# A change to a kernel

A Trainium2 kernel in Tile. Each change is traced through the code before it is run; then its result is given, and at the end why.

## The inputs

From the reference program:

~~~python
D_MODEL = 1024
BATCH = 1
SEQ = 2048
DEPTH = 1
MIX_WIDTH = D_MODEL
ATT_WIDTH = MIX_WIDTH // 2
POOL_WIDTH = MIX_WIDTH - ATT_WIDTH
HEAD_DIM = 64
N_Q_HEADS = ATT_WIDTH // HEAD_DIM
N_KV_HEADS = 2
Q_PER_KV = N_Q_HEADS // N_KV_HEADS
KV_WIDTH = N_KV_HEADS * HEAD_DIM
Q_BLOCK = 128
GRID_W = 64
AXIS_ROPE_DIM = HEAD_DIM // 2
ROPE_THETA = 10000.0
POOL_WINDOWS = (2, 4, 8, 16)
N_POOL_GROUPS = len(POOL_WINDOWS)
POOL_GROUP_DIM = POOL_WIDTH // N_POOL_GROUPS
IN_PROJ_WIDTH = ATT_WIDTH + 2 * KV_WIDTH + POOL_WIDTH
D_FF = 2816
CONV_W = 3
N_MOD = 6
EPS = 1e-6
kernel_name = "hybrid_gqa_pool_convffn_adaln_block"
_drawn_inputs = setup_inputs
def setup_inputs(seed: int = 0) -> dict:
    key = jax.random.key(seed)
    ks = jax.random.split(key, 16)
    f32 = jnp.float32
    nrm = lambda k, shape, s: jax.random.normal(k, shape, f32) * s
    return {
        "x": nrm(ks[0], (BATCH, SEQ, D_MODEL), 1.0),
        "c": nrm(ks[1], (BATCH, D_MODEL), 1.0),
        "w_ada": nrm(ks[2], (DEPTH, D_MODEL, N_MOD * D_MODEL), 0.5 * D_MODEL ** -0.5),
        "b_ada": nrm(ks[3], (DEPTH, N_MOD * D_MODEL), 0.01),
        "norm1_g": 1.0 + nrm(ks[4], (DEPTH, D_MODEL), 0.02),
        "w_in": nrm(ks[5], (DEPTH, D_MODEL, IN_PROJ_WIDTH), D_MODEL ** -0.5),
        "q_norm_g": 1.0 + nrm(ks[6], (DEPTH, HEAD_DIM), 0.02),
        "k_norm_g": 1.0 + nrm(ks[7], (DEPTH, HEAD_DIM), 0.02),
        "w_pool": nrm(ks[8], (DEPTH, N_POOL_GROUPS, POOL_GROUP_DIM, POOL_GROUP_DIM), POOL_GROUP_DIM ** -0.5),
        "pool_scale": 1.0 + nrm(ks[9], (DEPTH, POOL_WIDTH), 0.1),
        "w_out": nrm(ks[10], (DEPTH, MIX_WIDTH, D_MODEL), MIX_WIDTH ** -0.5),
        "norm2_g": 1.0 + nrm(ks[11], (DEPTH, D_MODEL), 0.02),
        "w_up": nrm(ks[12], (DEPTH, D_MODEL, 2 * D_FF), D_MODEL ** -0.5),
        "conv_w": nrm(ks[13], (DEPTH, CONV_W, 2 * D_FF), CONV_W ** -0.5),
        "conv_b": nrm(ks[14], (DEPTH, 2 * D_FF), 0.01),
        "w_down": nrm(ks[15], (DEPTH, D_FF, D_MODEL), D_FF ** -0.5),
    }
def setup_inputs(seed=0):
    import zlib
    import numpy as np
    out = dict(_drawn_inputs(seed))
    spreads = {}
    factors = {'b_ada': 5.252,
     'norm1_g': 8.0,
     'q_norm_g': 8.0,
     'k_norm_g': 8.0,
     'pool_scale': 2.97,
     'norm2_g': 8.0,
     'conv_b': 34.441}
    for name, (base, spread) in spreads.items():
        noise = np.random.default_rng([zlib.crc32(name.encode()), seed]).standard_normal(out[name].shape)
        drawn = base * np.exp(spread * noise) if base else spread * noise
        out[name] = __import__('jax').numpy.asarray(drawn.astype(out[name].dtype))
    for name, factor in factors.items():
        out[name] = (out[name] * factor).astype(out[name].dtype)
    return out
~~~

## The kernel

This version passes the check below. Parts that the changes do not touch are left out, as marked.

~~~python
from contextlib import ExitStack
import numpy as np
import concourse.bass as bass
import concourse.tile as tile
from concourse import mybir
from concourse.masks import make_identity
from concourse._compat import with_exitstack
F32 = mybir.dt.float32
F32R = mybir.dt.float32r
BF16 = mybir.dt.bfloat16
AF = mybir.ActivationFunctionType
ALU = mybir.AluOpType
AX = mybir.AxisListType
PSUM = bass.MemoryType.PSUM
P = 128
T = 2048
D = 1024
KD = D // P
NH = 8
HD = 64
NKV = 2
NG = 4
D_FF = 2816
NF = D_FF // P
EPS = 1e-6
BT = 256
NB = T // BT
QC = 512
NC = T // QC
NKT = T // P
HT = 1024
SL = 342
def step(gen, n=1):
    for _ in range(n):
        try:
            next(gen)
        except StopIteration:
            return False
    return True
def drain(gen):
    for _ in gen:
        pass
@with_exitstack
def hybrid_block(ctx: ExitStack, tc: tile.TileContext, x, c, w_ada, b_ada, norm1_g, w_in,
# ... lines 45 to 47 left out
    V, S, G, PE, SP = nc.vector, nc.scalar, nc.gpsimd, nc.tensor, nc.sync
# ... lines 49 to 54 left out
    def rows(v):
        return v.rearrange("(a p) -> a p", p=P)
# ... lines 57 to 60 left out
    g_scr = tc.dram_tile([P, D], F32, name="g_scr")
    wo_scr = tc.dram_tile([2, D, D], F32, name="wo_scr")
    x1_scr = tc.dram_tile([T, D], F32, name="x1_scr")
    h2_scr = tc.dram_tile([KD, P, T], F32, name="h2_scr")
    r_scr = tc.dram_tile([NH * NC, 2, 1, QC], F32, name="r_scr")
    const = ctx.enter_context(tc.tile_pool(name="const", bufs=1))
    ident = const.tile([P, P], F32, name="ident")
    make_identity(nc, ident)
    identr = const.tile([P, P], F32R, name="identr")
    V.tensor_copy(out=identr, in_=ident)
    ones = const.tile([P, P], F32, name="ones")
    G.memset(ones, 1.0)
    onesz = const.tile([P, 192], F32, name="onesz")
    G.memset(onesz, 0.0)
    G.memset(onesz[:, 64:128], 1.0)
    onesr = const.tile([P, 192], F32R, name="onesr")
    V.tensor_copy(out=onesr, in_=onesz)
    mhalf = const.tile([P, 16], F32, name="mhalf")
    G.memset(mhalf, -0.5)
    cols = const.tile([P, 256], F32, name="cols")
    mod_c = const.tile([P, 4, KD], F32, name="mod_c")
    CC, CB, CN1, CN2, CPS, CCB, CW = 0, 8, 56, 64, 72, 76, 128
    def wcol(tap, j):
        n = tap * 44 + j
        return cols[:, CW + n:CW + n + 1] if n < 128 else cols[:, 120 + n - 128:121 + n - 128]
    def rstd_of(pool, ss, n, inv):
        r = pool.tile([P, n], F32, tag=f"rstd{n}", name="rstd", bufs=2)
        G.tensor_scalar(out=r, in0=ss, scalar1=inv, scalar2=EPS, op0=ALU.mult, op1=ALU.add)
        G.tensor_tensor(out=r, in0=r, in1=mhalf[:, 0:n], op=ALU.pow)
        return r
    with tc.tile_pool(name="p1", bufs=1) as p1, \
            tc.tile_pool(name="ps1", bufs=1, space=PSUM) as ps1:
        wi_hi, wi_lo = ([p1.tile([P, KD, n], F32R, name=f"wi_{nm}{n}") for n in (768, 512)]
                        for nm in ("hi", "lo"))
        def wcols(w, c0, n):
            return w[0][:, :, c0:c0 + n] if c0 < 768 else w[1][:, :, c0 - 768:c0 - 768 + n]
        rows_c = p1.tile([P, 2, BT], F32, tag="hf", name="rows_c", bufs=2)[0:8, 0, 0:P]
        SP.dma_start(out=rows_c, in_=rows(c[0]))
        tpc = ps1.tile([P, 512], F32, tag="tp", name="tpcc", bufs=2)
        PE.transpose(out=tpc[:, 0:8], in_=rows_c, identity=ident[0:8, 0:8])
        cact = const.tile([P, KD], F32, name="cact")
        S.activation(out=cact, in_=tpc[:, 0:8], func=AF.Silu)
        rows_a = p1.tile([P, P], F32, tag="rows", name="rows_a", bufs=2)
        G.memset(rows_a, 0.0)
        SP.dma_start(out=rows_a[8:56], in_=rows(b_ada))
        SP.dma_start(out=rows_a[56:64], in_=rows(norm1_g))
        SP.dma_start(out=rows_a[64:72], in_=rows(norm2_g))
        SP.dma_start(out=rows_a[72:76], in_=rows(pool_scale))
        SP.dma_start(out=rows_a[76:120], in_=rows(conv_b))
        cw = conv_w.rearrange("w (a p) -> (w a) p", p=P)
        SP.dma_start(out=rows_a[120:124], in_=cw[128:132])
        rows_b = p1.tile([P, P], F32, tag="rows", name="rows_b", bufs=2)
        SP.dma_start(out=rows_b, in_=cw[0:128])
        tp = ps1.tile([P, 512], F32, tag="tp", name="tpc", bufs=2)
        PE.transpose(out=tp[:, 0:128], in_=rows_a, identity=ident)
        PE.transpose(out=tp[:, 128:256], in_=rows_b, identity=ident)
        V.tensor_copy(out=cols, in_=tp[:, 0:256])
        g10 = p1.tile([P, 10, HD], F32, name="g10")
        qkrow = p1.tile([P, P], F32, tag="rows", name="qkrow", bufs=2)[0:1, :]
        SP.dma_start(out=qkrow[:, 0:64], in_=q_norm_g.unsqueeze(0))
        SP.dma_start(out=qkrow[:, 64:128], in_=k_norm_g.unsqueeze(0))
        gq = ps1.tile([P, 512], F32, tag="tp", name="gq", bufs=2)
# ... lines 123 to 125 left out
        def big(tag):
            t = p1.tile([P, KD, BT], F32R, tag=tag, name=f"big_{tag}", bufs=2).bitcast(F32)
            t = t.rearrange("p k t -> p (k t)")
            return [t[:, 0:D], t[:, D:2 * D]]
        def small(tag, shape, dtype=F32R, bufs=1):
            t = p1.tile(shape, dtype, tag=tag, name=f"small_{tag}", bufs=bufs)
            if dtype is F32R:
                t = t.bitcast(F32)
            if len(shape) == 3:
                t = t.rearrange("p a b -> p (a b)")
            elif len(shape) == 4:
                t = t.rearrange("p a b c -> p (a b c)")
            return t[:, 0:D]
        BG = V
        def gen_acc(sec, acc, stage, ahead=2, eng=V):
            was = []
            def load(k):
                if k < KD:
                    was.append(stage())
                    SP.dma_start(out=was[k], in_=w_ada[k * P:(k + 1) * P, sec * D:(sec + 1) * D])
# ... lines 146 to 157 left out
        def mod_col(sec, slot, acc):
            ps = ps1.tile([P, 512], F32, tag="pu", name=f"mc{sec}", bufs=2)
            for j in range(KD):
                PE.matmul(ps[:, j:j + 1], acc[:, j * P:(j + 1) * P], ones[:, 0:1], start=True, stop=True)
            tc.keep_in_program_order(
                V.tensor_tensor(out=mod_c[:, slot], in0=ps[:, 0:KD],
                                in1=cols[:, CB + 8 * sec:CB + 8 * sec + 8], op=ALU.add))
        def mod_scale(slot, cn):
            V.scalar_tensor_tensor(out=mod_c[:, slot], in0=mod_c[:, slot], scalar=1.0,
                                   in1=cols[:, cn:cn + 8], op0=ALU.add, op1=ALU.mult)
        def new_acc(sec):
            return p1.tile([P, D], F32, tag="macc", name=f"macc{sec}", bufs=1)
        def stage():
            return p1.tile([P, D], F32, tag="stage", name="stage", bufs=2)
        def gen_col(sec, slot, cn=None):
            acc = new_acc(sec)
            yield from gen_acc(sec, acc, stage, eng=BG)
            for _ in range(4):
                yield
            mod_col(sec, slot, acc)
            if cn is not None:
                mod_scale(slot, cn)
            yield
        def gen_row(sec, slot):
# ... lines 182 to 187 left out
            for n in range(2):
                ps = ps1.tile([P, 512], F32, tag="pu", name=f"mr{sec}_{n}", bufs=2)
# ... lines 190 to 198 left out
            for i, k in enumerate(ks):
# ... lines 200 to 206 left out
                wh = p1.tile([P, D], F32R, tag="woh", name=f"woh{k}", bufs=1)
# ... lines 208 to 213 left out
        def gen_h(b):
            xns = []
            for t in range(2):
                tok = b * BT + t * P
                xt = p1.tile([P, D], F32, tag="xt", name=f"xt{tok}", bufs=3)
                SP.dma_start(out=xt, in_=x[tok:tok + P])
                junk = p1.tile([P, D], BF16, tag="junk", name=f"junk{tok}", bufs=1)
                ss = p1.tile([P, 1], F32, tag="ss", name=f"ss{tok}", bufs=2)
# ... lines 222 to 226 left out
            h_hi = p1.tile([P, KD, BT], F32R, tag="h_hi", name=f"h_hi{b}", bufs=2)
            h_lo = p1.tile([P, KD, BT], F32R, tag="h_lo", name=f"h_lo{b}", bufs=2)
            hts[b] = (h_hi, h_lo)
            for kp in range(KD // 2):
                tp = ps1.tile([P, 2, BT], F32, tag="tp", name=f"tp{b}_{kp}", bufs=2)
                hf = p1.tile([P, 2, BT], F32, tag="hf", name=f"hf{b}_{kp}", bufs=2)
# ... lines 233 to 250 left out
        def stage_a():
            it[0] += 1
            return bufs_a[(it[0] - 1) % len(bufs_a)]
# ... lines 254 to 272 left out
        wp_hi = p1.tile([P, NG, P], F32R, name="wp_hi")
        wp_lo = p1.tile([P, NG, P], F32R, name="wp_lo")
        wps = stage()[:, 0:NG * P].rearrange("p (g d) -> p g d", g=NG)
        SP.dma_start(out=wps, in_=w_pool.rearrange("g c d -> c g d"))
        S.copy(out=wp_hi, in_=wps)
        V.tensor_tensor(out=wp_lo, in0=wps, in1=wp_hi.bitcast(F32), op=ALU.subtract)
        edge = p1.tile([P, NG, 16], F32, name="edge")
# ... lines 280 to 287 left out
        UW = BT + 24
        RB = 0
        prev_u = [None] * NG
        def gen_u(b, us):
            h_hi, h_lo = hts[b]
            last = b == NB - 1
            for g in range(NG):
                u = p1.tile([P, UW], F32, tag=f"u{g}", name=f"u{b}_{g}", bufs=2 + g // 2)
# ... lines 296 to 301 left out
                ps = ps1.tile([P, 512], F32, tag="pu", name=f"pu{b}_{g}", bufs=2)
# ... lines 303 to 312 left out
        def gen_qkv(b, t, chains):
# ... lines 314 to 316 left out
            pa = ps1.tile([P, 512], F32, tag="pq", name=f"pa{tok}", bufs=3)
            pb = ps1.tile([P, 512], F32, tag="pq", name=f"pb{tok}", bufs=3)
# ... lines 319 to 325 left out
            raw = p1.tile([P, 10, HD], F32, tag="raw", name=f"raw{tok}", bufs=2)
# ... lines 327 to 329 left out
            vst = p1.tile([P, NKV, P], F32R, tag="vst", name=f"vst{tok}", bufs=2)
# ... lines 331 to 337 left out
            cs_t = p1.tile([P, 2, HD], F32, tag="rope", name=f"rope{tok}", bufs=2)
            SP.dma_start(out=cs_t, in_=rope[tok:tok + P])
            chains.append((b, tok, raw, cs_t))
        def gen_rope(b, tok, raw, cs_t, res):
            E = V if b >= RB else G
            t1 = p1.tile([P, 10, HD], F32, tag="t1", name=f"t1{tok}", bufs=1)
# ... lines 344 to 346 left out
            ss = p1.tile([P, 10], F32, tag="ss10", name=f"ss10{tok}", bufs=2)
# ... lines 348 to 365 left out
            khl = p1.tile([P, NKV, 4, HD], F32R, tag="khl", name=f"khl{tok}", bufs=1)
# ... lines 367 to 372 left out
            qhl = p1.tile([P, NH, 2, HD], F32R, tag="qhl", name=f"qhl{tok}", bufs=1)
# ... lines 374 to 378 left out
        def gen_tr(tok, qhl, khl):
            for _ in range(4):
                yield
            tr = ps1.tile([P, 4, P], F32R, tag="tr", name=f"trk{tok}", bufs=1)
# ... lines 383 to 388 left out
            kst = p1.tile([P, 2 * NKV, P], F32, tag="kst", name=f"kst{tok}", bufs=1)
# ... lines 390 to 393 left out
            else:
                qst = p1.tile([P, NH, P], F32, tag="qst", name=f"qst{tok}", bufs=1)
            for hb in range(2):
                tr = ps1.tile([P, 4, P], F32R, tag="tr", name=f"tr{tok}_{hb}", bufs=1)
# ... lines 398 to 403 left out
        def windows(b, us):
            last = b == NB - 1
            nout = BT + (8 if last else 0)
            L = 16 + BT + (8 if last else 0)
            res = []
            for g in range(NG):
# ... lines 410 to 412 left out
                for lev in range(g + 1):
                    sh = 1 << lev
                    dst = p1.tile([P, UW], F32, tag=f"win{lev % 2}", name=f"win{b}_{g}_{lev}", bufs=1)
# ... lines 416 to 418 left out
                pf = p1.tile([P, 264], F32, tag="pf", name=f"pf{b}_{g}", bufs=1)
# ... lines 420 to 431 left out
                ph = p1.tile([P, 264], F32R, tag="ph", name=f"ph{b}_{g}", bufs=2)
                pl = p1.tile([P, 264], F32R, tag="pl", name=f"pl{b}_{g}", bufs=2)
# ... lines 434 to 438 left out
        def gen_mix(b, us):
            nout = BT + (8 if b == NB - 1 else 0)
            t0 = b * BT
            mst = [p1.tile([P, NG, 264], F32R, tag=f"mst{i}", name=f"mst{b}_{i}", bufs=1) for i in range(2)]
# ... lines 443 to 446 left out
            for g in range(NG):
# ... lines 448 to 452 left out
                ps = ps1.tile([P, 512], F32, tag="pu", name=f"pm{b}_{g}", bufs=2)
# ... lines 454 to 464 left out
        def chain(*gens):
            for g in gens:
                yield from g
        late = chain(gen_row(2, 0), gen_col(3, 2), gen_col(4, 3, CN2), gen_row(5, 1))
# ... lines 469 to 519 left out
    with tc.tile_pool(name="po", bufs=1, side="right", reuse_waits="tile") as po, \
            tc.tile_pool(name="ps2", bufs=1, space=PSUM, reuse_waits="tile") as ps2:
        ctx2 = ExitStack()
        ctx4 = ExitStack()
        pw = ctx4.enter_context(tc.tile_pool(name="pw", bufs=1, side="right", reuse_waits="tile"))
        px = ctx2.enter_context(tc.tile_pool(name="px", bufs=1, side="right", reuse_waits="tile"))
        p2 = ctx2.enter_context(tc.tile_pool(name="p2", bufs=1, reuse_waits="tile"))
        kA = p2.tile([P, NKV, T], F32R, name="kA")
        kB = p2.tile([P, NKV, T], F32R, name="kB")
        vt = p2.tile([P, NKT, 5 * HD], F32R, name="vt")
        p2.tile([P, QC], F32, tag="att", name="att_place", bufs=1)
        wo = [[pool.tile([P, 4, D], F32R, name=f"wo{half}_{i}") for i in range(2)]
              for half, pool in ((0, po), (1, pw))]
        def load_kv(a):
            for t0, t1 in ((0, T - BT), (T - BT, T)):
                for i, m in enumerate((kA, kB)):
                    G.dma_start(out=m[:, a, t0:t1], in_=k_scr[i, a, :, t0:t1])
                G.dma_start(out=vt[:, t0 // P:t1 // P, 192 * a:192 * a + P],
                            in_=v_scr[t0:t1, a].rearrange("(n p) d -> p n d", p=P))
        def load_wo(half):
            for i, m in enumerate(wo[half]):
                G.dma_start(out=m, in_=wo_scr[i, half * 4 * P:(half + 1) * 4 * P].rearrange(
                    "(k p) n -> p k n", p=P))
        V.tensor_copy(out=vt[:, :, 128:192], in_=ones[:, 0:64].unsqueeze(1).broadcast_to([P, NKT, 64]))
        units = [(c_, h) for c_ in range(NC) for h in range(NH)]
        NU = len(units)
        qtiles = {}
        def load_q(u):
            if u >= NU:
                return
            c_, h = units[u]
            qa = p2.tile([P, QC], F32R, tag="qa", name=f"qa{u}", bufs=3)
            qb = p2.tile([P, QC], F32R, tag="qb", name=f"qb{u}", bufs=3)
            cs = slice(c_ * QC, (c_ + 1) * QC)
            G.dma_start(out=qa, in_=q_scr[h, :, cs])
            G.dma_start(out=qb[0:64], in_=q_scr[h, 0:64, cs])
            qtiles[u] = (qa, qb)
        def gen_max(u):
# ... lines 558 to 560 left out
            mx = p2.tile([P, 4, 4], F32, tag="mx", name=f"mx{u}", bufs=2)
            for jq in range(16):
                for j, qt in ((jq // 4, jq % 4) if u == 0 else (jq % 4, jq // 4),):
                    ps = ps2.tile([P, 512], F32, tag="mx", name=f"pmx{u}_{qt}_{j}", bufs=2)
                    PE.matmul(ps, qa[:, qt * P:(qt + 1) * P], kA[:, a, j * 512:(j + 1) * 512],
                              start=True, stop=True)
                    V.tensor_reduce(out=mx[:, qt, j:j + 1], in_=ps, axis=AX.X, op=ALU.max)
                    yield
            nm = p2.tile([P, 4], F32R, tag="nm", name=f"nm{u}", bufs=2)
            V.tensor_reduce(out=nm, in_=mx, axis=AX.X, op=ALU.max, negate=True)
            row = ps2.tile([P, 512], F32, tag="mx", name=f"row{u}", bufs=2)
            yield
            for qt in range(4):
                PE.matmul(row[0:1, qt * P:(qt + 1) * P], nm[:, qt:qt + 1], identr, start=True, stop=True)
            S.copy(out=qb[64:65, :], in_=row[0:1, :])
            yield
        att = {}
        open_units = {}
        ONE_PE = 2
        E1, E2 = V, G
        def gen_unit(u):
            c_, h = units[u]
            a = h // 4
            qa, qb = qtiles.pop(u)
            acc = p2.tile([P, QC], F32, tag="acc", name=f"acc{u}", bufs=1)
            A = ps2.tile([P, 512], F32, tag="A", name=f"A{u}", bufs=1)
            B = ps2.tile([P, 512], F32, tag="B", name=f"B{u}", bufs=1)
            o64 = slice(64 * a, 64 * a + P)
            pend = []
            first = []
            def pv(kt, ph, pl):
                PE.matmul(A, vt[:, kt, 192 * a:192 * a + P], ph, start=kt == 0, stop=kt == NKT - 1)
                PE.matmul(B, vt[:, kt, 64 + 64 * a:192 + 64 * a], pl, start=kt == 0, stop=False)
                if kt >= NKT - ONE_PE:
                    PE.matmul(B, onesr[:, o64], ph, start=False, stop=False)
            for kt in range(NKT):
                ks = slice(kt * P, (kt + 1) * P)
                s = ps2.tile([P, 512], F32, tag="S", name=f"S{u}_{kt}", bufs=3)
                PE.matmul(s, kA[:, a, ks], qa, start=True, stop=False)
                PE.matmul(s, kB[0:65, a, ks], qb[0:65], start=False, stop=True)
                ph = p2.tile([P, QC], F32R, tag="ph", name=f"ph{u}_{kt}", bufs=4)
                pl = p2.tile([P, QC], F32R, tag="pl", name=f"pl{u}_{kt}", bufs=3)
                S.activation(out=ph, in_=s, func=AF.Exp, scale=0.125)
                S.activation(out=s, in_=s, func=AF.Exp, scale=0.125)
                V.tensor_tensor(out=pl, in0=s, in1=ph.bitcast(F32), op=ALU.subtract)
                if kt == 1:
                    G.tensor_tensor(out=acc, in0=first[0].bitcast(F32), in1=ph.bitcast(F32), op=ALU.add)
                elif 1 < kt < NKT - ONE_PE:
                    G.tensor_tensor(out=acc, in0=acc, in1=ph.bitcast(F32), op=ALU.add)
                first.append(ph)
                pend.append((kt, ph, pl))
                if len(pend) > 2:
                    pv(*pend.pop(0))
                yield
            while pend:
                pv(*pend.pop(0))
                yield
            PE.matmul(B, onesz[:, o64], acc, start=False, stop=True)
            dr = slice(64 * a, 64 * a + 64)
            rr = slice(64 - 64 * a, 128 - 64 * a)
            r0 = 64 - 64 * a
            o1 = p2.tile([P, QC], F32, tag="o1", name=f"o1{u}", bufs=1)
            rb = p2.tile([P, QC], F32, tag="rb", name=f"rb{u}", bufs=1)
            rc = p2.tile([P, 4], F32, tag="rc", name=f"rc{u}", bufs=2)
            S.copy(out=o1[dr], in_=A[rr])
            S.copy(out=o1[r0:r0 + 1], in_=B[r0:r0 + 1])
            V.tensor_tensor(out=o1[dr], in0=A[dr], in1=o1[dr], op=ALU.add)
            V.tensor_tensor(out=o1[dr], in0=B[dr], in1=o1[dr], op=ALU.add)
            if u == NU - 1:
                V.reciprocal(out=o1[r0:r0 + 1], in_=o1[r0:r0 + 1])
                open_units[u] = (o1, o1[r0:r0 + 1], dr)
                yield
                return
            SP.dma_start(out=r_scr[u, 0], in_=o1[r0:r0 + 1])
            SP.dma_start(out=rc, in_=r_scr[u, 0].rearrange("o (p i) -> (o p) i", i=4))
# ... lines 636 to 640 left out
        def finish(u):
            c_, h = units[u]
            o1, rb, dr = open_units.pop(u)
            if u == NU - 1:
                row, rb = rb, ps2.tile([P, 512], F32, tag="A", name="rb_last", bufs=1)
                PE.matmul(rb, ones[64 - dr.start:65 - dr.start, :], row, start=True, stop=True)
            if h == 0:
                pool = po if c_ % 2 else px
                att[c_] = pool.tile([P, 4, QC], F32R, tag="atth", name=f"atth{c_}", bufs=1), \
                    pool.tile([P, 4, QC], F32R, tag="attl", name=f"attl{c_}", bufs=1)
            if h % 2 == 0:
                att["f"] = p2.tile([P, QC], F32, tag="att", name=f"att{u}", bufs=1)
# ... lines 653 to 655 left out
            E = V if u == NU - 1 else E1
            E.tensor_tensor(out=at[lo:lo + 64], in0=o1[dr], in1=rb[dr], op=ALU.mult)
            if h % 2 == 1:
                S.copy(out=ah[:, h // 2], in_=at)
                E = V if u == NU - 1 else E2
                E.tensor_tensor(out=al[:, h // 2], in0=at, in1=ah[:, h // 2].bitcast(F32),
                                op=ALU.subtract)
        def load_mix(c_):
            cs = slice(c_ * QC, (c_ + 1) * QC)
            src = []
            for i in range(2):
                m = pw.tile([P, NG, QC], F32R, tag=f"mix{i}", name=f"mix{i}_{c_}", bufs=1)
                G.dma_start(out=m, in_=mix_scr[i, :, :, cs].rearrange("g p t -> p g t"))
                src.append(m)
            return src
        def gen_half(ps, src, half, t, n, start, stop):
            (sh, sl), (wh, wl) = src, wo[half]
            ts_, ns = slice(t * P, (t + 1) * P), slice(n * 512, (n + 1) * 512)
            i = 0
            for k in range(4):
                for l_, r_ in ((sh, wh), (sh, wl), (sl, wh)):
                    PE.matmul(ps, l_[:, k, ts_], r_[:, k, ns], start=start and i == 0, stop=stop and i == 11)
                    i += 1
                    yield
        def gen_out(c_, half, wait=0):
# ... lines 681 to 684 left out
            if half == 0:
                src = att.pop(c_)
            for t in range(4):
                tok = c_ * QC + t * P
                for n in range(2):
                    ns = slice(n * 512, (n + 1) * 512)
                    x1 = px.tile([P, 512], F32, tag="x1", name=f"x1{tok}_{n}_{half}", bufs=2)
                    SP.dma_start(out=x1, in_=x[tok:tok + P, ns] if half == 1 else x1_scr[tok:tok + P, ns])
                    ps = ps2.tile([P, 512], F32, tag="misc", name=f"po{tok}_{n}_{half}", bufs=1)
                    yield from gen_half(ps, src, half, t, n, True, True)
                    V.tensor_tensor(out=x1, in0=ps, in1=x1, op=ALU.add)
                    SP.dma_start(out=x1_scr[tok:tok + P, ns], in_=x1)
        def gen_ln2(t, x1, junk, hts, bank, stat, wait):
            tok = t * P
            ss = stat.tile([P, 1], F32, tag="ss2", name=f"ss2{tok}", bufs=2)
            S.activation(out=junk(), in_=x1, func=AF.Square, accum_out=ss)
            r = rstd_of(stat, ss, 1, 1.0 / D)
            for _ in range(wait[0]):
                yield
            V.tensor_scalar(out=x1, in0=x1, scalar1=r, scalar2=None, op0=ALU.mult)
            for _ in range(wait[1]):
                yield
            for q in range(2):
                tp = bank(f"tp2{tok}_{q}")
                for i in range(4):
                    k = q * 4 + i
                    PE.transpose(out=tp[:, i * P:(i + 1) * P], in_=x1[:, k * P:(k + 1) * P], identity=ident)
                    yield
                hv = hts(q)
# ... lines 714 to 717 left out
        def ln2_early(t):
            xt = pw.tile([P, NG, QC], F32R, tag="mix0", name=f"lx{t}", bufs=1)
            ht = pw.tile([P, NG, QC], F32R, tag="mix1", name=f"lh{t}", bufs=1)
            xt = xt.bitcast(F32).rearrange("p g t -> p (g t)")
            ht = ht.bitcast(F32).rearrange("p g t -> p (g t)")
            SP.dma_start(out=xt[:, 0:D], in_=x1_scr[t * P:(t + 1) * P])
            yield from gen_ln2(t, xt[:, 0:D], lambda: xt[:, D:2 * D], lambda q: ht[:, q * 512:(q + 1) * 512],
                               lambda nm: ps2.tile([P, 512], F32, tag="misc", name=nm, bufs=1), p2, LW)
        LW = (4, 4)
        tails = []
        def gen_tail_pool(tags, mix):
            for tag, bufs in tags:
                t, n = divmod(len(tails), 2)
                ps = ps2.tile([P, 512], F32, tag=tag, name=f"pt{t}_{n}", bufs=bufs)
                tails.append(ps)
                yield from gen_half(ps, mix, 1, t, n, True, False)
        mix3 = []
        def gen_first():
            mix3.extend(load_mix(NC - 1))
            for _ in range(12):
                yield
            yield from gen_tail_pool((("misc", 1), ("mx", 2), ("mx", 2)), mix3)
# ... lines 740 to 752 left out
        FU = 1
        rate = 0.0
        for u in range(NU):
            nxt = gen_max(u + 1) if u + 1 < NU else iter(())
            if u % NH == 0 and u or u == FU:
                drain(filler)
                c_ = u // NH
# ... lines 760 to 762 left out
            for _ in gen_unit(u):
                n += 1
                step(nxt)
                frac += rate
                while frac >= 1:
                    step(filler)
                    frac -= 1
                if n == 10 and u > 0:
                    finish(u - 1)
                if n == 2:
# ... lines 773 to 787 left out
        pa = ctx3.enter_context(tc.tile_pool(name="pa", bufs=1, reuse_waits="tile"))
        PARTS = ((0, 640, 322), (640, 768, 386), (1408, 640, 322))
        OPS = ("b11", "t2", "b21", "t3", "t1", "t4", "b22")
        def raw4(name):
            return pa.tile([P, D], F32, tag="raw4", name=name, bufs=4)
        def raw2(name):
            return pa.tile([P, 512], F32, tag="raw2", name=name, bufs=3)
        def gen_ops(p, res):
            o0, no, N = PARTS[p]
            pin = tc.keep_in_program_order if p else (lambda i: i)
            t = {}
            for nm in OPS:
                t[nm] = tuple(pa.tile([P, 4, 386], F32R, tag=f"{nm}{i}", name=f"{nm}{i}_{p}", bufs=1)
# ... lines 801 to 805 left out
            for k in range(4):
                hb = []
                for kh in range(2):
                    kk = 4 * kh + k
                    r = raw4(f"hb{p}_{k}_{kh}")[:, 0:2 * N]
                    SP.dma_start(out=r[:, c0:c1], in_=h2_scr[kk, :, lo:hi])
                    S.activation(out=r[:, c0:c1], in_=r[:, c0:c1], func=AF.Identity,
# ... lines 813 to 815 left out
                    if c1 < 2 * N:
                        G.memset(r[:, c1:2 * N], 0.0)
                    hb.append(r)
                    yield
                b11, b12, b21, b22 = hb[0][:, 0:N], hb[0][:, N:2 * N], hb[1][:, 0:N], hb[1][:, N:2 * N]
                def split(nm, src):
                    h_, l_ = t[nm][0][:, k, 0:N], t[nm][1][:, k, 0:N]
                    if p == 0 and nm in ("t1", "t3"):
                        V.tensor_copy(out=h_, in_=src)
                    else:
                        pin(S.copy(out=h_, in_=src))
                    pin(V.tensor_tensor(out=l_, in0=src, in1=h_.bitcast(F32), op=ALU.subtract))
                t1 = raw2(f"t1_{p}_{k}")[:, 0:N]
                G.tensor_tensor(out=t1, in0=b12, in1=b11, op=ALU.subtract)
                t2 = raw2(f"t2_{p}_{k}")[:, 0:N]
                G.tensor_tensor(out=t2, in0=b22, in1=t1, op=ALU.subtract)
                t3 = raw2(f"t3_{p}_{k}")[:, 0:N]
                G.tensor_tensor(out=t3, in0=b22, in1=b12, op=ALU.subtract)
                split("b11", b11)
                split("b21", b21)
                yield
# ... lines 837 to 846 left out
        def gen_w(p, j, res):
            raw = []
            for gv in range(2):
                st = raw4(f"wr{p}_{j}_{gv}").rearrange("p (k f) -> p k f", k=KD)
                f0 = gv * D_FF + j * P
                SP.dma_start(out=st, in_=w_up[:, f0:f0 + P].rearrange("(k p) f -> p k f", p=P))
                raw.append(st.rearrange("p k f -> p (k f)"))
            yield
            g, v = raw
            a11, a12, a21, a22 = g[:, 0:512], g[:, 512:1024], v[:, 0:512], v[:, 512:1024]
            w = {}
            E = V if (p, j) == (0, 0) else G
            def split(nm, src):
                h_ = pv.tile([P, 4, P], F32R, tag="whi", name=f"wh_{nm}{p}_{j}", bufs=7)
                l_ = pv.tile([P, 4, P], F32R, tag="wlo", name=f"wl_{nm}{p}_{j}", bufs=7)
                hf, lf = h_.rearrange("p k f -> p (k f)"), l_.rearrange("p k f -> p (k f)")
                S.copy(out=hf, in_=src)
                eng = V if E is V or PARTS[p][1] < 768 and nm in ("s3", "s4") else G
                eng.tensor_tensor(out=lf, in0=src, in1=hf.bitcast(F32), op=ALU.subtract)
                w[nm] = (h_, l_)
            split("a11", a11)
            yield
            s1, s2 = raw2(f"s1_{p}_{j}"), raw2(f"s2_{p}_{j}")
            E.tensor_tensor(out=s1, in0=a21, in1=a22, op=ALU.add)
            E.tensor_tensor(out=s2, in0=s1, in1=a11, op=ALU.subtract)
            split("s2", s2)
# ... lines 873 to 887 left out
        TW = ((1, 4), (1, 2), (1, 2), (1, 2))
        def gen_tail_att():
            src = att.pop(NC - 1)
            for t in range(4):
                tok = (NC - 1) * QC + t * P
                x1 = pv.tile([P, D], F32, tag=f"y{t}", name=f"x1{tok}", bufs=1)
                SP.dma_start(out=x1, in_=x[tok:tok + P])
                for n in range(2):
                    ns = slice(n * 512, (n + 1) * 512)
                    ps = tails[2 * t + n]
                    yield from gen_half(ps, src, 0, t, n, False, True)
                    V.tensor_tensor(out=x1[:, ns], in0=ps, in1=x1[:, ns], op=ALU.add)
                SP.dma_start(out=x1_scr[tok:tok + P], in_=x1)
                aux.append(gen_ln2(tok // P, x1, lambda: raw2("junk").bitcast(BF16),
                                   lambda q: raw2("ht"), lambda nm: bank(nm), pa, TW[t]))
                step(aux[-1])
        def bank(nm):
            if ps3:
                return ps3[0].tile([P, 512], F32, tag="py", name=nm, bufs=3)
            return ps2.tile([P, 512], F32, tag="S", name=nm, bufs=3)
        ops, wres = {}, {}
        aux, ps3 = [], []
        prep = gen_ops(0, ops)
        while step(rest):
            step(prep)
        drain(rest)
        ctx4.close()
        pv = ctx3.enter_context(tc.tile_pool(name="pv", bufs=1, reuse_waits="tile"))
        wg = gen_w(0, 0, wres)
        n = 0
        for _ in gen_tail_att():
            n += 1
            if n % 4 == 0 and not step(prep):
                step(wg)
        drain(prep)
        drain(wg)
    with tc.tile_pool(name="p3", bufs=1, reuse_waits="tile") as p3, \
            tc.tile_pool(name="ps3", bufs=1, space=PSUM, reuse_waits="tile") as ps3_:
        ps3.append(ps3_)
        def gen_wd(p, j, n, tag=""):
            src = p3.tile([P, 512], F32, tag="wds", name=f"wds{p}_{j}_{n}", bufs=2)
            SP.dma_start(out=src, in_=w_down[j * P:(j + 1) * P, n * 512:(n + 1) * 512])
            yield
            shape = [P, 4, P] if tag else [P, 512]
            pool = pv if tag else p3
            h_ = pool.tile(shape, F32R, tag=tag + "hi" if tag else "wdh", name=f"wdh{p}_{j}_{n}", bufs=7 if tag else 3)
            l_ = pool.tile(shape, F32R, tag=tag + "lo" if tag else "wdl", name=f"wdl{p}_{j}_{n}", bufs=7 if tag else 3)
            if tag:
                h_, l_ = (m.rearrange("p a b -> p (a b)") for m in (h_, l_))
            S.copy(out=h_, in_=src)
            eng = V if PARTS[p][1] < 768 else G
            eng.tensor_tensor(out=l_, in0=src, in1=h_.bitcast(F32), op=ALU.subtract)
            wds[(p, j, n)] = (h_, l_)
            yield
        G1, O0, O1, O2 = 2, 0, 1, 2
        PROD = (("1", "a11", "b11"), ("6", "s2", "t2"), ("2", "a12", "b21"), ("7", "s3", "t3"),
                ("5", "s1", "t1"), ("4", "a22", "t4"), ("3", "s4", "b22"))
        def gen_up(p, j, kmajor, res):
            o0, no, N = PARTS[p]
            w = wres.pop((p, j))
            o = ops[p]
            ug = p3.tile([P, 772], F32, tag="ug", name=f"ug{p}_{j}", bufs=1)
            uv = p3.tile([P, 772], F32, tag="uv", name=f"uv{p}_{j}", bufs=1)
            p1s = p3.tile([P, 386], F32, tag="p1s", name=f"p1s{p}_{j}", bufs=1)[:, 0:N]
            w1 = p3.tile([P, 386], F32, tag="w1", name=f"w1{p}_{j}", bufs=1)[:, 0:N]
            w7 = p3.tile([P, 386], F32, tag="w7", name=f"w7{p}_{j}", bufs=1)[:, 0:N]
            res.append((p, j, ug, uv))
            def bank(i):
                py = kmajor and i < 2
                return ps3_.tile([P, 512], F32, tag="py" if py else "pp", name=f"pp{PROD[i][0]}{p}_{j}",
                                bufs=3 if py else 5)[:, 0:N]
            def prod(ps, i, k):
                (ah, al), (bh, bl) = w[PROD[i][1]], o[PROD[i][2]]
                for m, (l_, r_) in enumerate(((ah, bh), (ah, bl), (al, bh))):
                    mm = PE.matmul(ps, l_[:, k], r_[:, k, 0:N], start=k == 0 and m == 0, stop=k == 3 and m == 2)
                    if kmajor:
                        tc.keep_in_program_order(mm)
                    yield
            def add(i, ps):
                if i == 0:
                    S.copy(out=p1s, in_=ps)
                elif i == 1:
                    V.tensor_tensor(out=w1, in0=ps, in1=p1s, op=ALU.add)
                elif i == 2:
                    V.tensor_tensor(out=ug[:, 0:N], in0=ps, in1=p1s, op=ALU.add)
                elif i == 3:
                    V.tensor_tensor(out=w7, in0=ps, in1=w1, op=ALU.add)
                elif i == 4:
                    V.tensor_tensor(out=uv[:, N:2 * N], in0=ps, in1=w7, op=ALU.add)
                    V.tensor_tensor(out=w1, in0=ps, in1=w1, op=ALU.add)
                elif i == 5:
                    V.tensor_tensor(out=uv[:, 0:N], in0=w7, in1=ps, op=ALU.subtract)
                else:
                    V.tensor_tensor(out=ug[:, N:2 * N], in0=ps, in1=w1, op=ALU.add)
            if kmajor:
                banks = [bank(i) for i in range(7)]
# ... lines 984 to 986 left out
                for i in range(7):
                    add(i, banks[i])
            else:
                for i in range(7):
                    ps = bank(i)
                    for k in range(4):
                        yield from prod(ps, i, k)
                    add(i, ps)
        def gen_gate(p, j, ug, uv):
            o0, no, N = PARTS[p]
            ac = []
            for gv, u in ((0, ug), (1, uv)):
                fj = gv * NF + j
                t_ = p3.tile([P, 768], F32, tag=f"ac{gv}", name=f"ac{gv}{p}_{j}", bufs=1)[:, 0:no]
                S.activation(out=t_, in_=u[:, 1:1 + no], func=AF.Identity,
                             scale=wcol(1, fj), bias=cols[:, CCB + fj:CCB + fj + 1])
                yield
                V.scalar_tensor_tensor(out=t_, in0=u[:, 0:no], scalar=wcol(0, fj), in1=t_,
                                       op0=ALU.mult, op1=ALU.add)
                yield
                V.scalar_tensor_tensor(out=t_, in0=u[:, 2:2 + no], scalar=wcol(2, fj), in1=t_,
                                       op0=ALU.mult, op1=ALU.add)
                if gv == 0:
                    S.activation(out=t_, in_=t_, func=AF.Silu)
                yield
                ac.append(t_)
            ag, av = ac
            V.tensor_tensor(out=ag, in0=ag, in1=av, op=ALU.mult)
            gh = p3.tile([P, 768], F32R, tag="gh", name=f"gh{p}_{j}", bufs=2)[:, 0:no]
            gl = p3.tile([P, 768], F32R, tag="gl", name=f"gl{p}_{j}", bufs=2)[:, 0:no]
            S.copy(out=gh, in_=ag)
            yield
            V.tensor_tensor(out=gl, in0=ag, in1=gh.bitcast(F32), op=ALU.subtract)
            gres[(p, j)] = (gh, gl)
            yield
        def down(p, js, n, t):
            ns = slice(n * 512, (n + 1) * 512)
            ts_ = slice(t * P, (t + 1) * P)
            ps = ps3_.tile([P, 512], F32, tag="py", name=f"py{p}_{js[0]}_{t}_{n}", bufs=3)
            i = 0
            for j in js:
                (gh, gl), (dh, dl) = gres[(p, j)], wds[(p, j, n)]
                for l_, r_ in ((gh, dh), (gh, dl), (gl, dh)):
                    PE.matmul(ps, l_[:, ts_], r_, start=i == 0, stop=i == 3 * len(js) - 1)
                    i += 1
            if js[0] == 0:
                S.copy(out=ys[t][:, ns], in_=ps)
            else:
                V.tensor_tensor(out=ys[t][:, ns], in0=ps, in1=ys[t][:, ns], op=ALU.add)
        def gen_down(p, js, n):
            for t in range(PARTS[p][1] // P):
                down(p, js, n, t)
                yield
        def gen_finish(p, n):
            ns = slice(n * 512, (n + 1) * 512)
            gb = p3.tile([P, 512], F32, tag="wds", name=f"gb{p}_{n}", bufs=2)
            SP.dma_start(out=gb, in_=g_scr[:, ns])
            for t in range(PARTS[p][1] // P):
                tok = PARTS[p][0] + t * P
                xr = raw2(f"xr{p}_{n}_{t}")
                SP.dma_start(out=xr, in_=x1_scr[tok:tok + P, ns])
                yt = ys[t][:, ns]
                V.tensor_tensor(out=yt, in0=yt, in1=gb, op=ALU.mult)
                V.tensor_tensor(out=yt, in0=yt, in1=xr, op=ALU.add)
                SP.dma_start(out=out[tok:tok + P, ns], in_=yt)
                yield
        def chain2(*gens):
            for g in gens:
                yield from g
        gres, wds = {}, {}
        seq = [(p, j) for p in range(len(PARTS)) for j in range(NF)]
        L = NF - 1
        gate = iter(())
        held = iter(())
        fin = iter(())
        for idx, (p, j) in enumerate(seq):
            nt = PARTS[p][1] // P
            nxt = gen_w(*seq[idx + 1], wres) if idx + 1 < len(seq) else iter(())
            late = (lambda p=p, j=j: chain2(gen_down(p, (j - 2,), 0), gen_down(p, (j - 2,), 1)))
            dn = late() if 2 <= j < L else iter(())
            if j == 2:
                drain(fin)
                while aux:
                    drain(aux.pop(0))
                ys = [(pv if t < 5 else p3).tile([P, D], F32, tag=f"y{t}", name=f"y{p}_{t}", bufs=1)
                      for t in range(nt)]
            wdg = chain2(*(gen_wd(p, j - 1, n) for n in range(1 if j == L else 2))) if j >= 1 else iter(())
            res = []
            n = 0
            done = 0
            for _ in gen_up(p, j, j == 0 and p > 0, res):
                n += 1
                if n % 11 == 3:
                    step(nxt)
                if n % 8 == 4:
                    step(gate)
                if n in (8, 20, 50, 60):
                    step(wdg)
                if (n - 4) * 2 * nt >= done * 78:
                    step(dn)
                    done += 1
                if n % 14 == 9:
                    step(fin)
                if aux and n % 4 == 1 and not step(aux[0]):
                    aux.pop(0)
            drain(dn)
            drain(gate)
            drain(nxt)
            drain(wdg)
            drain(held)
            held = iter(())
            if p > 0 and j == 0:
                fin = chain2(fin, gen_finish(p - 1, 1))
            gate = gen_gate(*res[0])
            if j < L:
                continue
            if p + 1 < len(PARTS):
                opg = gen_ops(p + 1, ops)
                for n in range(2):
                    dn = gen_down(p, (L - 2,), n)
                    while step(dn):
                        step(gate, G1)
                        step(opg, O1 if n else O0)
                    drain(gen_wd(p, L if n == 0 else L - 1, n))
                drain(gate)
                dn = gen_down(p, (L - 1, L), 0)
                while step(dn):
                    step(opg, O2)
                drain(gen_wd(p, L, 1))
                drain(opg)
                held = gen_down(p, (L - 1, L), 1)
                fin = gen_finish(p, 0)
            else:
                wdg = chain2(gen_wd(p, L, 0, "w"), gen_wd(p, L - 1, 1, "w"), gen_wd(p, L, 1, "w"))
                dn = late()
                while step(dn):
                    step(gate)
                    step(wdg)
                drain(gate)
                drain(wdg)
                gb = raw4("gb_last")
                SP.dma_start(out=gb, in_=g_scr)
                for t in range(nt):
                    tok = PARTS[p][0] + t * P
                    xr = raw4(f"xr_last{t}")
                    SP.dma_start(out=xr, in_=x1_scr[tok:tok + P])
                    for n in range(2):
                        ns = slice(n * 512, (n + 1) * 512)
                        down(p, (L - 1, L), n, t)
                        yt = ys[t][:, ns]
                        V.tensor_tensor(out=yt, in0=yt, in1=gb[:, ns], op=ALU.mult)
                        V.tensor_tensor(out=yt, in0=yt, in1=xr[:, ns], op=ALU.add)
                        SP.dma_start(out=out[tok:tok + P, ns], in_=yt)
_INS = ["x", "c", "w_ada", "b_ada", "norm1_g", "w_in", "q_norm_g", "k_norm_g", "w_pool", "pool_scale",
        "w_out", "norm2_g", "w_up", "conv_w", "conv_b", "w_down"]
def _rope_table():
    f32 = np.float32
    row = np.repeat(np.arange(T // 64), 64).astype(f32)
    col = np.tile(np.arange(64), T // 64).astype(f32)
    inv = (f32(1.0) / np.power(f32(10000.0), np.arange(0, 32, 2, dtype=f32) / f32(32))).astype(f32)
    tab = np.zeros((T, 2, HD), f32)
    for ax, pos in enumerate((row, col)):
        ang = (pos[:, None] * inv[None, :]).astype(f32)
        cs, sn = np.cos(ang).astype(f32), np.sin(ang).astype(f32)
        o = 32 * ax
        tab[:, 0, o:o + 16] = cs
        tab[:, 0, o + 16:o + 32] = cs
        tab[:, 1, o:o + 16] = -sn
        tab[:, 1, o + 16:o + 32] = sn
    return tab
def kernel(**inputs):
    import concourse.bacc as bacc
# ... lines 1159 to 1161 left out
    for name in _INS:
        a = np.ascontiguousarray(inputs[name])
        arrays[f"in_{name}_dram"] = a
        args.append(nc.dram_tensor(f"in_{name}_dram", a.shape, mybir.dt.from_np(a.dtype),
# ... lines 1166 to 1168 left out
    args.append(nc.dram_tensor("in_rope_dram", tab.shape, F32, kind="ExternalInput").ap())
    args.append(nc.dram_tensor("out_0_dram", (1, T, D), F32, kind="ExternalOutput").ap())
    with tile.TileContext(nc) as tc:
        hybrid_block(tc, *args)
    r = run_bass_kernel_spmd(nc, [arrays], core_ids=[0])
    return r.results[0]["out_0_dram"]
~~~

## The check

Each version is built for the chip and then run in the instruction-level simulator with its race detector on. The run must end, and the outputs must be finite and agree with the reference within bounds. A version can fail by a data race, a semaphore race, a deadlock, NaN or inf, wrong values, a read of memory that it has not written, or a refusal by the build. The simulator fills memory that was never written with NaN and refuses most reads of bytes that still belong to an earlier tile. Tile gives a tile its slot at its first write; tiles of one tag take their slots in the order in which the code first writes them, while other ready work may be reordered; a deadlock over slots is found when the kernel is built.

## Change 1, to the kernel above

~~~diff
--- before.py
+++ after.py
@@ -1012,8 +1012,12 @@
                 ac.append(t_)
             ag, av = ac
             V.tensor_tensor(out=ag, in0=ag, in1=av, op=ALU.mult)
-            gh = p3.tile([P, 768], F32R, tag="gh", name=f"gh{p}_{j}", bufs=2)[:, 0:no]
-            gl = p3.tile([P, 768], F32R, tag="gl", name=f"gl{p}_{j}", bufs=2)[:, 0:no]
+            if (p, j) == seq[-1]:
+                gh, gl = (pa.tile([P, 4, 386], F32R, tag=f"b11{i}", name=f"g{i}_last", bufs=1)
+                          .rearrange("p a b -> p (a b)")[:, 0:no] for i in range(2))
+            else:
+                gh = p3.tile([P, 768], F32R, tag="gh", name=f"gh{p}_{j}", bufs=2)[:, 0:no]
+                gl = p3.tile([P, 768], F32R, tag="gl", name=f"gl{p}_{j}", bufs=2)[:, 0:no]
             S.copy(out=gh, in_=ag)
             yield
             V.tensor_tensor(out=gl, in0=ag, in1=gh.bitcast(F32), op=ALU.subtract)
@@ -1049,6 +1053,25 @@
                 V.tensor_tensor(out=yt, in0=yt, in1=gb, op=ALU.mult)
                 V.tensor_tensor(out=yt, in0=yt, in1=xr, op=ALU.add)
                 SP.dma_start(out=out[tok:tok + P, ns], in_=yt)
+                yield
+        gb_last = []
+        def gen_last(p):
+            gb = p3.tile([P, D], F32, tag="y5", name="gb_last", bufs=1)
+            gb_last.append(gb)
+            SP.dma_start(out=gb, in_=g_scr)
+            todo = []
+            nt = PARTS[p][1] // P
+            for t in range(nt + 1):
+                if t < nt:
+                    tok = PARTS[p][0] + t * P
+                    xr = raw4(f"xr_last{t}")
+                    SP.dma_start(out=xr, in_=x1_scr[tok:tok + P])
+                    G.tensor_tensor(out=ys[t], in0=ys[t], in1=gb, op=ALU.mult)
+                    todo.append((ys[t], xr))
+                if t > 0:
+                    yt, xr = todo.pop(0)
+                    V.tensor_tensor(out=yt, in0=yt, in1=xr, op=ALU.add)
+                yield
                 yield
         def chain2(*gens):
             for g in gens:
@@ -1071,6 +1094,10 @@
                 ys = [(pv if t < 5 else p3).tile([P, D], F32, tag=f"y{t}", name=f"y{p}_{t}", bufs=1)
                       for t in range(nt)]
             wdg = chain2(*(gen_wd(p, j - 1, n) for n in range(1 if j == L else 2))) if j >= 1 else iter(())
+            end = idx + 1 == len(seq)
+            if end:
+                wdg = chain2(wdg, gen_wd(p, L - 1, 1, "w"), gen_wd(p, L, 0, "w"), gen_wd(p, L, 1, "w"))
+                dn = gen_last(p)
             res = []
             n = 0
             done = 0
@@ -1080,7 +1107,7 @@
                     step(nxt)
                 if n % 8 == 4:
                     step(gate)
-                if n in (8, 20, 50, 60):
+                if n in (8, 20, 50, 60) or end and n % 8 == 0:
                     step(wdg)
                 if (n - 4) * 2 * nt >= done * 78:
                     step(dn)
@@ -1117,26 +1144,34 @@
                 held = gen_down(p, (L - 1, L), 1)
                 fin = gen_finish(p, 0)
             else:
-                wdg = chain2(gen_wd(p, L, 0, "w"), gen_wd(p, L - 1, 1, "w"), gen_wd(p, L, 1, "w"))
-                dn = late()
-                while step(dn):
-                    step(gate)
-                    step(wdg)
                 drain(gate)
-                drain(wdg)
-                gb = raw4("gb_last")
-                SP.dma_start(out=gb, in_=g_scr)
-                for t in range(nt):
+                halves = [(t, n) for t in range(nt) for n in range(2)]
+                ps_of = {}
+                def part(i, js):
+                    t, n = halves[i]
+                    if i not in ps_of:
+                        tag, bufs = ("pp", 5) if i in (3, 4, 5, 6, 7) else ("py", 3)
+                        ps_of[i] = ps3_.tile([P, 512], F32, tag=tag, name=f"pl{t}_{n}", bufs=bufs)
+                    ps = ps_of[i]
+                    for j_ in js:
+                        (gh, gl), (dh, dl) = gres[(p, j_)], wds[(p, j_, n)]
+                        for m, (l_, r_) in enumerate(((gh, dh), (gh, dl), (gl, dh))):
+                            PE.matmul(ps, l_[:, t * P:(t + 1) * P], r_, start=j_ == L - 2 and m == 0,
+                                      stop=j_ == L and m == 2)
+                    if js[-1] < L:
+                        return
+                    ns = slice(n * 512, (n + 1) * 512)
                     tok = PARTS[p][0] + t * P
-                    xr = raw4(f"xr_last{t}")
-                    SP.dma_start(out=xr, in_=x1_scr[tok:tok + P])
-                    for n in range(2):
-                        ns = slice(n * 512, (n + 1) * 512)
-                        down(p, (L - 1, L), n, t)
-                        yt = ys[t][:, ns]
-                        V.tensor_tensor(out=yt, in0=yt, in1=gb[:, ns], op=ALU.mult)
-                        V.tensor_tensor(out=yt, in0=yt, in1=xr[:, ns], op=ALU.add)
-                        SP.dma_start(out=out[tok:tok + P, ns], in_=yt)
+                    yt = ys[t][:, ns]
+                    yg = p3.tile([P, 512], F32, tag="wds", name=f"yg{t}_{n}", bufs=2)
+                    V.tensor_tensor(out=yg, in0=ps, in1=gb_last[0][:, ns], op=ALU.mult)
+                    V.tensor_tensor(out=yt, in0=yg, in1=yt, op=ALU.add)
+                    SP.dma_start(out=out[tok:tok + P, ns], in_=yt)
+                for i in range(5):
+                    part(i, (L - 2, L - 1))
+                for i in range(5):
+                    part(i, (L,))
+                    part(5 + i, (L - 2, L - 1, L))
 _INS = ["x", "c", "w_ada", "b_ada", "norm1_g", "w_in", "q_norm_g", "k_norm_g", "w_pool", "pool_scale",
         "w_out", "norm2_g", "w_up", "conv_w", "conv_b", "w_down"]
 def _rope_table():
~~~

### Trace

1. The hunks, in order. Constants: NF = 22, L = 21, `seq[-1]` = (2, 21), `PARTS[2]` = (1408, 640, 322), nt = 5.
- Hunk 1: `gh`, `gl` of (2, 21) come from pool `pa`, tags `b110`, `b111`, bufs 1, instead of `gh`/`gl` (bufs 2).
- Hunk 2: new `gen_last`: `gb` on tag `y5`, `xr` on `raw4`, GpSimd multiply and VectorE add into `ys[t]`.
- Hunk 3: on the last trip `wdg` gains three `gen_wd(..., "w")` on tags `whi`/`wlo` (bufs 7), and `dn = gen_last(p)`.
- Hunk 4: `wdg` is also stepped at `n % 8 == 0` on the last trip.
- Hunk 5: a new tail, `part(i, js)`, accumulates j = 19, 20, 21 in PSUM tags `py` (3) and `pp` (5); `yg` on tag `wds`.

2. Hunk 1, shape and slot. The view has 4 × 386 = 1544 columns and `no` = 640 fits; dtype F32R and bufs 1 match `gen_ops`. The earlier holder of `b110`/`b111` is `ops[2]["b11"]`, last read by product "1" of `gen_up(2, 21)`. `gate = gen_gate(*res[0])` for (2, 21) is emitted only at `drain(gate)`, after that loop. The release needs only matmuls written earlier, so no cycle forms here.

3. Are three gate results live at once without a slot clash? `gen_gate(2, 19)` runs during trip 20, `gen_gate(2, 20)` during trip 21. gh(19) takes the slot of gh(17), read by `gen_down(17)` in trip 19. gh(20) takes the slot of gh(18), read in trip 20, closed by `drain(dn)`. gh(21) lives in `b110`. Two slots hold 19 and 20 until the tail, and nobody else asks for them.

4. Does `ys` hold the right partial sum when `gen_last` scales it? `late()` runs for 2 ≤ j < 21 and covers j − 2 = 0..18, both halves. After trip 20 `ys[t]` is the sum over 0..18. `gen_last` makes it sum × gb + x1. The tail adds ps × gb with ps the sum over 19..21. The total equals the old formula. `dn = gen_last(p)` replaces `iter(())`, so no down step is lost.

5. `gen_last`, slots and engines. Tag `y5` in `p3` has the same shape [P, D] F32 and bufs 1. Its holder is y1_5, finished by `gen_finish(1, 1)`, drained at j == 2. Part 2 uses only y0..y4. `gb` is written by DMA before its first read. `raw4` has 4 slots: `nxt` is empty on the last trip, and the raw weights of `gen_w(2, 21)` were emitted in trip 20. xr0..xr3 take four slots; xr4 (t = 4) needs xr0, whose add is emitted at t = 1. GpSimd touches only SBUF. The generator has 12 yields and is finished by `drain(dn)`, so `gb_last[0]` exists before the tail. Tile orders the GpSimd write and the VectorE read of `ys[t]`.

6. Which down weights must live until the tail? Six pairs. (19,0) and (19,1) are made in trip 20 on `wdh`/`wdl` (bufs 3); (20,0) in trip 21 on the same tags. That is three slots; (20,0) takes the slot of (18,1), read in trip 20. Earlier, (19,0) takes the slot of (17,1), read in trip 19, and (19,1) that of (18,0), read by `dn` in trip 20 with no dependence on (19,1). The other three go to `whi`/`wlo`.

7. When are the `whi` weights written? `gen_up` yields 7 × 4 × 3 = 84 times; product i covers n = 12i+1..12i+12. `wdg` steps fall at n = 8, 16, 20, 24, 32, 40, 48, 50, 56. Each `gen_wd` has two yields: DMA, then copy and subtract. (20,0): 8, 16. (20,1): 20, 24. (21,0): 32, 40. (21,1): 48, 50. So `S.copy(out=h_, in_=src)` onto `whi` is emitted at n = 24, 40, 50.

8. Is a `whi` slot free at those points? All seven slots hold the weights of (2, 21), and `gen_w` is not running. Slots come free as products end: a11 at n = 12, s2 at 24, a12 at 36, s3 at 48. The yield at n = 24 follows the last matmul of product "6". At n = 24 two slots have all readers emitted, at n = 40 three, at n = 50 four, against demands 1, 2, 3. If slots were reused in allocation order, the first two are a11 and s2 by the printed `split` calls; the rest of `gen_w` is left out. Tile gives the slot at the first write from the free pool, and no product of `gen_up(2, 21)` reads these new tiles, so the wait can only delay them. In ordinary trips `gen_w` takes the same slots at n = 14, 25, 36, ..., as each product ends. The `wds` source slots (2) are released by the copy and subtract of each pair.

9. Tail PSUM. i = 0, 1, 2 take `py` (3 slots), i = 3, 4 take `pp`, all open after the first loop. Second loop: `part(0,(L,))` closes and evacuates py0; `part(5)` takes a third `pp`. `part(1)` frees py1; `part(6)` takes a fourth `pp`. `part(2)` frees py2; `part(7)` takes the fifth `pp`. `part(3)` frees one `pp`; `part(8)` and `part(9)` take freed `py` slots. Peaks are 3 of 3 and 5 of 5, 8 banks, with no new tag. The earlier `pp` tiles of `gen_up` are released by `add`, already emitted.

10. Accumulation flags. `start=j_ == L - 2 and m == 0` fires once per tile, `stop=j_ == L and m == 2` once. Each tile is [P, 512] fp32, one whole bank. The Trainium skill, PSUM — Partial Sum Buffer, states that a first matmul clears the written bits only in its own bank, so the interleaved groups leave each other alone. Nine matmuls per tile give hi·hi, hi·lo, lo·hi for each j.

11. Tail operands. `halves` has 10 entries, (t, n) = divmod(i, 2), each evacuated once, rows 1408..2047. `l_[:, t*P:(t+1)*P]` reaches column 640 = `no`. The `whi` tiles are viewed as [P, 512]. `V.tensor_tensor(out=yg, in0=ps, in1=gb_last[0][:, ns])` has one PSUM input. `yg` on `wds` has the same shape and bufs, and is read by the next VectorE add, so two slots cycle. `wds[...]` the dict has all six keys after `drain(wdg)`.

12. Removed block: its waits were all tile dependencies, which Tile rebuilds for the new accesses. No tag is new, so SBUF does not grow.

13. Weighing. No fault follows from the printed lines. The riskiest new access is the write of down weights into `whi`/`wlo` while `gen_up(2, 21)` still reads that tag; `n in (8, 20, 50, 60) or end and n % 8 == 0` places those writes at n = 24, 40, 50, after enough products have ended. The version should pass; a slot deadlock at build is the residual risk.

Verdict before the run: it passes the check (chance of passing: 85 in 100).

### Result

The version passed the check.

## Why change 1 passed

A near version deadlocked:

~~~text
DeadlockException: Deadlock detected!
Tile gh2_21_28818 (needed by I-28820, InstTensorCopy from kernel.py::1017) is waiting for a slot of tag 'gh' of pool 'p3' (bufs=2); all of that tag's slots are held by gh2_19_28570, gh2_20_28761.
Tile pl4_0_28927 (needed by I-28928, InstMatmult from kernel.py::1155) is waiting for a slot of tag 'py' of pool 'ps3' (bufs=3); all of that tag's slots are held by pl0_0_28822, pl0_1_28829, pl1_0_28836.
If the tiles on a line above must be live at the same time, raise bufs= for their tag or give some of them another tag.
  line 1202, in kernel: with tile.TileContext(nc) as tc:
~~~

From that version to this one:

~~~diff
--- before.py
+++ after.py
@@ -1013,6 +1013,10 @@
             ag, av = ac
             V.tensor_tensor(out=ag, in0=ag, in1=av, op=ALU.mult)
-            gh = p3.tile([P, 768], F32R, tag="gh", name=f"gh{p}_{j}", bufs=2)[:, 0:no]
-            gl = p3.tile([P, 768], F32R, tag="gl", name=f"gl{p}_{j}", bufs=2)[:, 0:no]
+            if (p, j) == seq[-1]:
+                gh, gl = (pa.tile([P, 4, 386], F32R, tag=f"b11{i}", name=f"g{i}_last", bufs=1)
+                          .rearrange("p a b -> p (a b)")[:, 0:no] for i in range(2))
+            else:
+                gh = p3.tile([P, 768], F32R, tag="gh", name=f"gh{p}_{j}", bufs=2)[:, 0:no]
+                gl = p3.tile([P, 768], F32R, tag="gl", name=f"gl{p}_{j}", bufs=2)[:, 0:no]
             S.copy(out=gh, in_=ag)
             yield
~~~

The fragile point is the lifetime of the gate tiles. The tail accumulates j = 19, 20 and 21 in one PSUM tile per half, so three `gh` tiles are live together, while the tag has `bufs=2`. The rule: a slot is released only after the tile's last access, here its last reader.

In the near version gh2_21 waits for a slot held by gh2_19 and gh2_20. Their last readers include `part(5 + i, (L - 2, L - 1, L))` for halves 8 and 9. Half 8 is pl4_0, which waits for `py`, held by pl0_0, pl0_1 and pl1_0. Those three are evacuated only in `part(i, (L,))`, which reads gh2_21. The cycle was found while building, so no program existed.

The branch `if (p, j) == seq[-1]:` breaks it. The last pair goes to `b110`/`b111`, 1544 columns for 640 needed, whose last printed readers are the matmuls of product "1" of `gen_up`, already emitted. In the original kernel `dn = late()` read gh(19) to the end without needing gh(21), which freed the slot. A chip run of this version: not run.

The trace in hindsight. The forecast was right. Steps 2 and 3 decided it: gh(21) on `b110` leaves the two `gh` slots to 19 and 20. Step 13 ranked the `whi`/`wlo` writes as riskiest; the near version failed on `gh` instead, and the trace did not spell out the cycle through `py`. Step 8 rested on left-out lines of `gen_w` for the slot order, step 5 for the release of the `raw4` weights. The result settles the residual doubt of step 13: the build found no slot deadlock on `whi`/`wlo`, `raw4`, `py` or `pp`.

To carry over. When a change merges several accumulation steps into PSUM tiles that stay open, count how many operand tiles of each tag are live at once against `bufs`. Then check whether the last reader of an old tile waits, through a PSUM slot, on the new tile of the same tag.
